# A change to a kernel

A Trainium2 kernel in raw Bass. Each change is traced through the code before it is run; then its result is given, and at the end why.

## The inputs

From the reference program:

~~~python
D_MODEL = 2048
BATCH = 1
SEQ = 256
DEPTH = 1
F32 = jnp.float32
CHUNK = 64
N_META = 16
N_MIXERS = 3
CONV_WIDTH = 31
MLA_HEADS = D_MODEL // 128
MLA_Q_LORA = D_MODEL // 4
MLA_KV_LORA = D_MODEL // 8
MLA_NOPE = 128
MLA_ROPE = 64
MLA_V = 128
ROPE_THETA = 10000.0
Q_BLOCK = 128
HGRN_HEAD_DIM = 128
HGRN_HEADS = D_MODEL // HGRN_HEAD_DIM
HGRN_BLOCK = 16
N_EXPERTS = 32
N_GROUPS = 4
EXPERTS_PER_GROUP = N_EXPERTS // N_GROUPS
TOP_K = 2
EXPERT_FF = D_MODEL // 4
MOE_BLOCK = 256
DEEPNORM_ALPHA = (2 * DEPTH) ** 0.25
DEEPNORM_BETA = (8 * DEPTH) ** -0.25
N_CONV_LAYERS = len(range(0, DEPTH, N_MIXERS))
N_MLA_LAYERS = len(range(1, DEPTH, N_MIXERS))
N_HGRN_LAYERS = len(range(2, DEPTH, N_MIXERS))
LN_EPS = 1e-5
RMS_EPS = 1e-6
kernel_name = 'hybrid_chunk_causal_conv_mla_hgrn2_moe'
~~~

The reference program's inputs, by name, type and shape:

~~~text
x: float32 [1, 256, 2048]
meta_tokens: float32 [16, 2048]
ln_mix_g: float32 [1, 2048]
ln_mix_b: float32 [1, 2048]
ln_ffn_g: float32 [1, 2048]
ln_ffn_b: float32 [1, 2048]
conv_pw1_w: float32 [1, 2048, 4096]
conv_pw1_b: float32 [1, 4096]
conv_dw_w: float32 [1, 31, 2048]
conv_dw_b: float32 [1, 2048]
conv_ln_g: float32 [1, 2048]
conv_ln_b: float32 [1, 2048]
conv_pw2_w: float32 [1, 2048, 2048]
conv_pw2_b: float32 [1, 2048]
mla_wdq: float32 [0, 2048, 512]
mla_q_norm_g: float32 [0, 512]
mla_wuq: float32 [0, 512, 3072]
mla_wdkv: float32 [0, 2048, 320]
mla_kv_norm_g: float32 [0, 256]
mla_wukv: float32 [0, 256, 4096]
mla_wo: float32 [0, 2048, 2048]
hgrn_w_in: float32 [0, 2048, 8192]
hgrn_lb_logits: float32 [1, 2048]
hgrn_norm_g: float32 [0, 128]
hgrn_wo: float32 [0, 2048, 2048]
router_w: float32 [2048, 32]
router_b: float32 [32]
moe_w_gate: float32 [1, 32, 2048, 512]
moe_w_up: float32 [1, 32, 2048, 512]
moe_w_down: float32 [1, 32, 512, 2048]
~~~

## The kernel

This version passes the check below. Parts that the changes do not touch are left out, as marked.

~~~python
import concourse.bass as bass
from concourse import mybir
from concourse.bass import ds
from contextlib import ExitStack
D = 2048
SEQ = 256
META = 16
LEN = META + SEQ
TAPS = 31
E = 32
GROUPS = 4
PER = E // GROUPS
FF = 512
P = 128
KT = D // P
TT = SEQ // P
SLOTS = 64
BLOCKS = SEQ // SLOTS
ALPHA = 2.0 ** 0.25
LN_EPS = 1e-5
PAD = TAPS - 1 - META
PAR = 5 + TAPS
# ... lines 23 to 25 left out
W1_CHUNKS = 2 * KT
W_CHUNKS = W1_CHUNKS + KT
QUAD = 4
QUADS = E // QUAD
PW2_LEAD = 2
MID_QUAD = 4
N_CONSTS = 9
# ... lines 33 to 38 stand in the diff
AFTER_LOGITS = 24
TERMS = 17
PAIR_OF = (0, 1, 2, 1)
# ... lines 42 to 48 stand in the diff
    f32r = mybir.dt.float32r
    ALU, ACT, AX = mybir.AluOpType, mybir.ActivationFunctionType, mybir.AxisListType
    ctx = ExitStack()
    with ctx:
        def sb(name, shape, dt=f32):
            return ctx.enter_context(nc.sbuf_tensor(name, shape, dt))
        def sem(name):
            return ctx.enter_context(nc.semaphore(name))
# ... lines 57 to 65 left out
        s_hi = xT_r[:, :, 0:SEQ]
        xT = ring_xT[:, RING * 2048:RING * 2048 + KT * LEN].rearrange("p (k t) -> p k t", t=LEN)
        squares = xT[:, :, 0:SEQ]
        hT = xT[:, :, 0:SEQ]
        s_lo = under("s_lo", [P, KT, SEQ])
        conv = sb("conv", [P, KT, SEQ])
# ... lines 72 to 76 left out
        h_lo_all = sb("h_lo_all", [P, 2, D])
        gain, bias = (conv[:, 8 * a:8 * a + 8, :].rearrange("p k t -> p (k t)") for a in range(2))
        gain_cols, bias_cols = sb("gain_cols", [P, KT]), sb("bias_cols", [P, KT])
        gain_k, bias_k = sb("gain_k", [P, KT]), sb("bias_k", [P, KT])
        row_sums = sb("row_sums", [P, 2, E])
        offset = sb("offset", [P, TT, E])
        par = sb("par", [P, KT * PAR])
        glu_sig = sb("glu_sig", [P, 2, LEN])
        u = sb("u", [P, 2, PAD + LEN])
        terms_r = under("terms_r", [P, TERMS, SEQ])
# ... lines 87 to 92 stand in the diff
        ident = sb("ident", [P, P])
        ident_alpha = sb("ident_alpha", [P, P])
        b2_cols = sb("b2_cols", [P, KT])
        b2_parts = sb("b2_parts", [P, 2, KT], f32r)
        ones_r = sb("ones_r", [P, P], f32r)
        before = sb("before", [P, P], bf16)
        ones_b = sb("ones_b", [P, P], bf16)
        rw = sb("rw", [P, KT * E])
        logit_parts = glu_sig[:, 0, 0:SEQ]
# ... lines 102 to 134 left out
        xgT = conv[:, :, :].rearrange("p k (i s) -> p k i s", i=QUAD)
# ... lines 136 to 140 left out
        midT = par[:, 0:256].rearrange("p (c s) -> p c s", c=2)
        result = ring[:, 0:TT, :]
        wd_end = wd.rearrange("e (f p) n -> e p f n", p=P)
        ps = ctx.enter_context(nc.psum_tensor("ps", [P, 8, 512], f32))
        def running(j):
            bank = 7 - j % 2
            return ps[:, bank, 0:SEQ], ps[:, bank, SEQ:2 * SEQ]
        def products_of(j):
            return terms[:, SUMMED * (j % 2):SUMMED * (j % 2) + SUMMED, :]
        ps_sums = ps[:, 0, SEQ:SEQ + 2 * E]
        ps_raw = ps[:, 6, 0:TT * E].rearrange("p (t e) -> p t e", t=TT)
        ps_score, ps_hot, ps_rank0 = (ps[:, 7, a * TT * E:(a + 1) * TT * E].rearrange("p (t e) -> p t e", t=TT)
                                      for a in range(3))
        small = 3 * TT * E
        gscore, gmark = (ps[:, 7, small + a * TT * GROUPS:small + (a + 1) * TT * GROUPS]
# ... lines 156 to 162 stand in the diff
        ROWS_BANK = (4, 6)
        ROWS_AT = (64, 96)
        ps_gu, ps_mid, ps_pT = ps[:, 0, :], ps[:, 1, 0:256], ps[:, 1, 256:512]
        ps_y, ps_x, ps_add = ps[:, 2:4, :], ps[:, 4:6, :], ps[:, 6:8, :]
        arrived = [sem(f"arrived{s}") for s in range(RING)]
        arrived_odd, arrived_h = sem("arrived_odd"), sem("arrived_h")
# ... lines 169 to 184 left out
        made = sem("made")
        begun = sem("begun")
        taps = sem("taps")
        pool_terms = sem("pool_terms")
        pooled = sem("pooled")
        sums = sem("sums")
        kept = sem("kept")
        ones_r_s = sem("ones_r_s")
        b2_hi, b2_lo, b2_rows_s = sem("b2_hi"), sem("b2_lo"), sem("b2_rows_in")
# ... lines 194 to 199 stand in the diff
        root_made = sem("root_made")
        pool_steps = sem("pool_steps")
        scaled = sem("scaled")
        silu_c = sem("silu_c")
        pw2 = sem("pw2")
# ... lines 205 to 245 left out
        def wait(eng, s, value):
            if isinstance(value, int) and value <= 0:
                return
            eng.wait_ge(s, value)
        w1_v = w1.rearrange("(p k) n -> p k n", k=KT)
        DVE_LOWS = (1,)
        def piece(c, q):
            size = KT // PIECES[c]
            return slice(q * size, (q + 1) * size)
        def by_rows(chunk):
            return chunk.rearrange("p (k n) -> p k n", k=KT)
        def first_rounded(eng, c, q):
            if q < PIECES[c] - 1:
                eng.wait_ge(w_first_hi[c], q + 1)
            else:
                eng.wait_ge(w_hi, c + 1)
        def low_made(eng, n):
            if isinstance(n, int) and n <= max(DVE_LOWS):
                if n in DVE_LOWS:
                    eng.wait_ge(w_lo_dve, DVE_LOWS.index(n) + 1)
                else:
                    eng.wait_ge(w_lo, n + 1 - sum(m < n for m in DVE_LOWS))
            else:
                eng.wait_ge(w_lo, n + 1 - len(DVE_LOWS))
# ... lines 270 to 278 left out
        LOADS = [("gate", 0, 0), ("up", 0, 2), ("gate", 1, 4), ("up", 1, 6), ("down", 0, 8), ("down", 1, 10)]
        def landed_before(s):
            return W_CHUNKS // RAW if s < RAW else 0
        def chunk_used(eng, s, items):
            if not (isinstance(items, int) and items <= 0):
# ... lines 284 to 289 stand in the diff
            return n_is(n, 1) or n_is(n, 2)
        def normed_in(k):
            return [a <= k < b for a, b in NORMED].index(True)
        def n_is_first(n):
            return isinstance(n, int) and n == 0
# ... lines 295 to 299 left out
        def load_quads(eng):
            eng.wait_ge(pairs_s, 1)
            return eng.value_load(quads_i[0:1, 0:1], min_val=QUADS, max_val=BLOCKS * QUADS)
        def load_last(eng):
            return eng.value_load(quads_i[0:1, 1:2], min_val=QUADS - 1, max_val=BLOCKS * QUADS - 1)
        def load_late(eng):
            return eng.value_load(quads_i[0:1, 3:4], min_val=MID_QUAD, max_val=(BLOCKS - 1) * QUADS + MID_QUAD)
        def load_late_adds(eng):
            return eng.value_load(quads_i[0:1, 4:5], min_val=16 * MID_QUAD - 8,
                                  max_val=16 * ((BLOCKS - 1) * QUADS + MID_QUAD) - 8)
        def load_last_adds(eng):
            return eng.value_load(quads_i[0:1, 2:3], min_val=16 * (QUADS - 1) - 8, max_val=16 * (BLOCKS * QUADS - 1) - 8)
        @block.sync
        def _(sp):
# ... lines 314 to 321 left out
            def pw1_chunks(i, xT_v=None):
                for c in range(8):
                    col = (c % 2) * D + (4 * i + c // 2) * P
                    if xT_v is not None and c < 2:
                        first_pieces(c, col, xT_v)
                        continue
# ... lines 328 to 331 left out
                    if xT_v is not None and c == 2:
                        sp.dma_start(par[:, :], par_in).then_inc(par_s, 16)
# ... lines 334 to 345 left out
            for dst, src in ((gain_k, ln1_g), (bias_k, ln1_b)):
                sp.dma_start(dst[:, :].rearrange("p (g c) -> p g c", g=2),
                             src.rearrange("o (g p c) -> p (o g) c", g=2, c=8)).then_inc(cols_s, 16)
# ... lines 349 to 356 left out
            sp.wait_ge(w_used, W1_CHUNKS)
# ... lines 358 to 378 left out
            def second_in_halves(e):
                for half in range(2):
# ... lines 381 to 384 left out
                    for w_v, slot in ((wg_v, 0), (wu_v, 2)):
                        src = w_v[ds(e, 1), 0, :, :].rearrange("o p n -> (o p) n")
                        sp.dma_start(ring[:, slot + half, :], src[:, half * 2048:(half + 1) * 2048]
                                     ).then_inc(arrived[slot + half], 16)
            def expert_chunks(n, e, q, after=None, own=False, ends=False):
# ... lines 390 to 396 left out
                for kind, a, s in LOADS:
# ... lines 398 to 410 left out
                    src = w_v[ds(e, 1), a, :, :].rearrange("o p n -> (o p) n")
# ... lines 412 to 428 left out
                    sp.dma_start(ring[:, s:s + 2, :].rearrange("p a n -> p (a n)"), src).then_inc(arrived[s], 16)
# ... lines 430 to 438 left out
            last = load_last(sp)
# ... lines 440 to 448 left out
            sp.wait_ge(freed[UP_END], QUAD * last + QUAD)
# ... lines 450 to 457 left out
        def _(pool):
            n_marks = [0]
            def mark(ins):
                n_marks[0] += 1
                ins.then_inc(marks, 1)
                pool.wait_ge(marks, n_marks[0])
            def const(ins):
                ins.then_inc(consts, 1)
# ... lines 466 to 487 left out
            def pool_sum(tile, j):
                part = products_of(j)
                last = isinstance(tile, int) and tile == KT - 1
# ... lines 491 to 494 left out
                nc.gpsimd.tensor_tensor(part[:, 0, :], part[:, 0, :], part[:, 1, :], ALU.add
                                        ).then_inc(pool_steps if last else pooled, 1)
# ... lines 497 to 508 left out
            def shift_tiles(a, b):
# ... lines 510 to 512 left out
                nc.gpsimd.tensor_tensor(part, part, shift.rearrange("p (o t) -> p o t", o=1)
                                        .broadcast_to([P, b - a, SEQ]), ALU.subtract).then_inc(centred, 1)
            def inverse_root(count, dst, var):
                pool.wait_ge(var_ready, count)
                nc.gpsimd.tensor_tensor(dst, var, minus_half[:, 0:dst.shape[1]], ALU.pow).then_inc(root_made, 1)
# ... lines 518 to 536 left out
            for n in range(W1_CHUNKS + 2, W_CHUNKS):
# ... lines 538 to 541 left out
            for n in range(4):
                t, g = n % 2, n // 2
                part = slice(8 * g, 8 * g + 8)
# ... lines 545 to 548 left out
            for n in range(4):
                t, g = n % 2, n // 2
                part = slice(8 * g, 8 * g + 8)
                nc.gpsimd.tensor_tensor(by_k(t, g), h_hi[:, t, part, :].bitcast(f32), h_lo[:, t, part, :].bitcast(f32),
                                        ALU.add).then_inc(h_sum, 1)
            inverse_root(1 + TT, rstd[:, :], mv[:, :, 1])
            pool.wait_ge(bias2_s, 16)
            for c in range(4):
                cols = slice(c * 512, (c + 1) * 512)
                pool.wait_ge(scaled_r, c + 1)
                nc.gpsimd.tensor_tensor(result[:, 1, cols], result[:, 1, cols], bias[:, cols], ALU.add
                                        ).then_inc(out_pool, 1)
        @block.scalar
        def _(act):
            def preload(func):
                act.preload_act_table(func)
            def high(n, c):
                act.wait_ge(arrived[raw_slot(c)], 16 * (n - c) // RAW + 16 * (c // RAW) + 16)
                wait(act, w_used, n - PARTS + 1)
                nc.scalar.activation(ring_r[:, hi_slot(c), :], ring[:, raw_slot(c), :], ACT.Copy
                                     ).then_inc(w_hi, 1)
            preload(ACT.Sigmoid)
            for c in range(2):
                for q in range(PIECES[c]):
                    ks, last = piece(c, q), q == PIECES[c] - 1
                    if c == 0:
                        act.wait_ge(xT_in_s[q], 16)
                        nc.scalar.activation(x_hi[:, ks, :], xT[:, ks, :], ACT.Copy).then_inc(x_hi_s, 1)
                    act.wait_ge(arrived[raw_slot(c)] if last else w_first_in[c][q], 16)
                    nc.scalar.activation(by_rows(ring_r[:, hi_slot(c), :])[:, ks, :],
                                         by_rows(ring[:, raw_slot(c), :])[:, ks, :], ACT.Copy
                                         ).then_inc(w_hi if last else w_first_hi[c], 1)
            for n in range(2, PARTS):
                high(n, n)
# ... lines 583 to 588 stand in the diff
                    last = isinstance(tile, int) and tile == KT - 1
                    at = tile * PAR
                    first = isinstance(tile, int) and tile == 0
                    def gate():
                        act.wait_ge(w_used, 2 * tile + 2)
                        wait(act, made, tile - 1)
                        nc.scalar.activation(glu_sig[:, j % 2, :], ps[:, 2 * PAIR_OF[j] + 1, 0:LEN], ACT.Sigmoid,
                                             bias=par[:, ds(at + 1, 1)]).then_inc(glu_s, 1)
                    if first:
                        gate()
                    elif isinstance(i, int) and j == 0:
                        gate()
# ... lines 601 to 607 stand in the diff
                    if not last and not first:
# ... lines 609 to 615 stand in the diff
                            ins = nc.scalar.activation(running(j)[m], u[:, j % 2, k:k + SEQ], ACT.Identity,
# ... lines 617 to 623 stand in the diff
                                                   scale=par[:, ds(at + 5 + k, 1)])
                    ins.then_inc(pool_terms, 1)
                    if first:
                        for m in range(2):
                            high(m + PARTS, m + PARTS)
                    if isinstance(tile, int) and 0 < tile <= SHIFT_TILES:
                        keep_before(i, j)
            def keep_before(i, j):
                tile = 4 * i + j - 1
                act.wait_ge(taps, tile * TILE_OPS + TILE_OPS)
                nc.scalar.activation(conv[:, ds(tile, 1), :].rearrange("p o t -> p (o t)"),
                                     running((j + 3) % 4)[1], ACT.Copy).then_inc(kept, 1)
            gates_of(0)
            act.wait_ge(consts, N_CONSTS)
            nc.scalar.activation(ones_r[:, :], ones[:, :], ACT.Copy).then_inc(ones_r_s, 1)
            gates_of(1)
# ... lines 640 to 655 stand in the diff
            nc.scalar.activation(newton, rstd_c, ACT.Square).then_inc(root_2, 1)
            nc.scalar.activation(minus_root, rstd_c, ACT.Copy, scale=-0.5).then_inc(root_2, 1)
            preload(ACT.Silu)
            for k in range(KT):
                if k == NORMED[-1][0]:
                    high(W1_CHUNKS + PARTS, PARTS)
                act.wait_ge(scaled, normed_in(k) + 1)
                nc.scalar.activation(conv[:, k, :], conv[:, k, :], ACT.Silu,
                                     scale=par[:, k * PAR + 3:k * PAR + 4],
                                     bias=par[:, k * PAR + 4:k * PAR + 5]).then_inc(silu_c, 1)
            act.wait_ge(cols_s, 64)
            for w, cols in enumerate((gain_k, bias_k)):
                nc.scalar.activation(ln_parts[:, w, 0, :], cols[:, :], ACT.Copy).then_inc(ln_hi, 1)
            for n in range(W1_CHUNKS + PARTS + 1, W_CHUNKS):
                high(n, n)
            preload(ACT.Sigmoid)
            for n in range(4, 4 * TT):
# ... lines 673 to 676 left out
                nc.scalar.activation(h[:, n // 4, n % 4 * 512:(n % 4 + 1) * 512], ps[:, n, :], ACT.Copy
                                     ).then_inc(raw_1, 1)
            for n in range(4):
                t, half = n // 2, n % 2
                act.wait_ge(hT_ps, n + 1)
                nc.scalar.activation(hT[:, 8 * half:8 * half + 8, t * P:(t + 1) * P],
                                     ps[:, 4 * t + 2 * half:4 * t + 2 * half + 2, :]
                                     .rearrange("p b (k c) -> p (b k) c", c=P), ACT.Copy).then_inc(hT_sb, 1)
            act.wait_ge(logits, 1)
            nc.scalar.activation(logit_parts[:, 0:P], ps[:, 0, 0:P], ACT.Copy).then_inc(logit_sb, 1)
            def high_rows(n):
                t, g = n % 2, n // 2
                act.wait_ge(normed, t + 1)
                nc.scalar.activation(h_hi[:, t, 8 * g:8 * g + 8, :], by_k(t, g), ACT.Copy).then_inc(h_hi_s, 1)
# ... lines 691 to 696 left out
            preload(ACT.Silu)
            def copy_x(i):
                chunk_used(act, UP_END, QUAD * i)
                for b in range(8):
                    act.wait_ge(x_ps, 8 * i + b + 1)
                    for k in (2 * b, 2 * b + 1):
                        ins = nc.scalar.activation(xgT[:, k, :, :].rearrange("p i s -> p (i s)"),
                                                   ps_x[:, b % 2, k % 2 * 256:(k % 2 + 1) * 256], ACT.Identity,
                                                   scale=gain_k[:, k:k + 1], bias=bias_k[:, k:k + 1])
                    ins.then_inc(x_sb, 1)
# ... lines 707 to 728 left out
            last = load_last(act)
# ... lines 730 to 737 left out
            act.wait_ge(add_ps, 16 * last + 8)
            for c in range(4):
# ... lines 740 to 742 left out
                if c == 1:
                    act.wait_ge(gain2_s, 16)
                    act.wait_ge(pT_sb, 2 * last + 2)
# ... lines 746 to 750 left out
            nc.scalar.activation(ps_gain[:, 2, :], gain[:, 2 * 512:3 * 512], ACT.Copy).then_inc(gain_ps, 1)
            act.wait_ge(rstd_2, 1)
            for c in range(4):
                act.wait_ge(centred_g, c + 1)
                part = result[:, 1, c * 512:(c + 1) * 512]
                nc.scalar.activation(part, part, ACT.Copy, scale=rstd[:, 1:2]).then_inc(scaled_r, 1)
        @block.vector
        def _(dve):
            n_step, n_root = [0], [0]
            def done(ins):
                n_step[0] += 1
                ins.then_inc(step, 1)
# ... lines 763 to 768 left out
            def refine(root, var, tmp, signal=None):
                done(nc.vector.tensor_tensor(tmp, root, root, ALU.mult))
                done(nc.vector.tensor_tensor(tmp, tmp, var, ALU.mult))
                done(nc.vector.tensor_scalar(tmp, tmp, -0.5, 1.5, ALU.mult, ALU.add))
                ins = nc.vector.tensor_tensor(root, root, tmp, ALU.mult)
                if signal is None:
                    done(ins)
                else:
                    ins.then_inc(signal, 1)
# ... lines 778 to 790 left out
            def make_u(tile):
                j = tile % 4
                dve.wait_ge(glu_s, tile + 1)
                nc.vector.scalar_tensor_tensor(
                    out=u[:, tile % 2, PAD:PAD + LEN], in0=ps[:, 2 * PAIR_OF[j], 0:LEN],
                    scalar=par[:, tile * PAR:tile * PAR + 1], in1=glu_sig[:, tile % 2, :],
                    op0=ALU.add, op1=ALU.mult).then_inc(made, 1)
            def conv_tile(tile):
# ... lines 799 to 808 stand in the diff
                                                   scalar=par[:, at + 5 + k:at + 6 + k], in1=dst,
                                                   op0=ALU.mult, op1=ALU.add).then_inc(taps, 1)
                if tile + 1 < KT:
# ... lines 812 to 822 stand in the diff
                if tile >= SHIFT_TILES:
                    dve.wait_ge(shifted, 1)
                    nc.vector.tensor_tensor(conv[:, tile, :], sums_ab[1], shift, ALU.subtract).then_inc(taps, 1)
                elif tile == 0:
                    nc.vector.tensor_copy(total_c, sums_ab[1]).then_inc(taps, 1)
                else:
                    nc.vector.tensor_tensor(total_c, sums_ab[1], total_c, ALU.add).then_inc(taps, 1)
# ... lines 830 to 832 left out
            def over_tiles(row, a, b):
                return row.rearrange("p (o t) -> p o t", o=1).broadcast_to([P, b - a, SEQ])
            def centre_tiles(c):
                a, b = NORMED[c]
                dve.wait_ge(centred, len(SHIFTED))
                part = conv[:, a:b, :]
                done(nc.vector.tensor_tensor(part, part, over_tiles(mean_sb, a, b), ALU.subtract))
            def scale_tiles(c):
                a, b = NORMED[c]
                part = conv[:, a:b, :]
                nc.vector.tensor_tensor(part, part, over_tiles(rstd_c, a, b), ALU.mult).then_inc(scaled, 1)
            def split_tiles(c):
                a, b = NORMED[c]
                dve.wait_ge(silu_c, b)
                nc.vector.tensor_copy(s_hi[:, a:b, :], conv[:, a:b, :]).then_inc(s_hi_s, 1)
                dve.wait_ge(s_hi_s, c + 1)
                nc.vector.tensor_tensor(s_lo[:, a:b, :], conv[:, a:b, :], s_hi[:, a:b, :].bitcast(f32),
                                        ALU.subtract).then_inc(s_lo_s, 1)
            dve.wait_ge(sums, 1)
            done(nc.vector.tensor_copy(mean_sb, ps_mean))
            done(nc.vector.tensor_tensor(newton, ps_mean, mean_sb, ALU.mult))
            dve.wait_ge(sums, 2)
            nc.vector.scalar_tensor_tensor(out=var_c, in0=ps_var, scalar=LN_EPS, in1=newton,
                                           op0=ALU.add, op1=ALU.subtract).then_inc(var_in, 1)
# ... lines 857 to 859 left out
            done(nc.vector.tensor_tensor(newton, newton, var_c, ALU.mult))
            dve.wait_ge(root_2, 2)
            done(nc.vector.scalar_tensor_tensor(out=rstd_c, in0=newton, scalar=-3.0, in1=minus_root,
                                                op0=ALU.add, op1=ALU.mult))
# ... lines 864 to 874 left out
            for cols, dst in ((bias_cols, bias_rw.rearrange("p (k e) -> p k e", e=E)), (gain_cols, rw_k)):
                nc.vector.tensor_tensor(dst, rw_k, cols[:, :].rearrange("p (k o) -> p k o", o=1)
                                        .broadcast_to([P, KT, E]), ALU.mult).then_inc(scaled_rw, 1)
            dve.wait_ge(scaled_rw, 2)
            for a, part in enumerate((bias_rw, rw[:, :])):
                nc.vector.tensor_reduce(row_sums[:, a, :], part.rearrange("p (k e) -> p e k", e=E), AX.X,
                                        ALU.add).then_inc(rows_sum_in, 1)
# ... lines 882 to 885 left out
            def norm_stats(t):
                for c in range(4 if t == 0 else 0):
                    cols = slice(c * 512, (c + 1) * 512)
                    dve.wait_ge(pw2, c + 1)
                    nc.vector.scalar_tensor_tensor(out=h[:, 0, cols], in0=h[:, 0, cols], scalar=ALPHA, in1=ps[:, c, :],
                                                   op0=ALU.mult, op1=ALU.add).then_inc(raw_0, 1)
                for c in range(4):
                    dve.wait_ge((raw_0, raw_1)[t], c + 1)
                    ins = nc.vector.bn_stats(stats[:, t, c, :], h[:, t, c * 512:(c + 1) * 512])
                done(ins)
                done(nc.vector.bn_aggr(mv[:, t, :], stats[:, t, :, :].rearrange("p c s -> p (c s)")))
                nc.vector.tensor_scalar(mv[:, t, 1:2], mv[:, t, 1:2], LN_EPS, None, ALU.add).then_inc(var_ready, 1)
# ... lines 898 to 902 left out
            def normalise(t):
                dve.wait_ge(hT_ps, 2 + 2 * t)
                nc.vector.tensor_scalar(h[:, t, :], h[:, t, :], mv[:, t, 0:1], rstd[:, t:t + 1],
                                        ALU.subtract, ALU.mult).then_inc(normed, 1)
# ... lines 907 to 920 left out
            for t in range(TT):
                ins = nc.vector.scalar_tensor_tensor(out=ps_raw[:, t, :], in0=ps_raw[:, t, :], scalar=rstd[:, t:t + 1],
                                                     in1=offset[:, t, :], op0=ALU.mult, op1=ALU.add)
            ins.then_inc(logit_sum, 1)
# ... lines 925 to 929 left out
            for t in range(TT):
                for g in range(GROUPS):
                    ins = nc.vector.max(top8[:, t, g, :], sel[:, t, g * PER:(g + 1) * PER])
# ... lines 933 to 943 left out
            for t in range(TT):
                ins = nc.vector.tensor_tensor(
# ... lines 946 to 954 left out
            for k in range(2):
                ins = nc.vector.tensor_tensor((ps_hot, hot[:, 1, :, :])[k], no_b,
# ... lines 957 to 980 left out
            for b in range(1, BLOCKS):
                ins = nc.vector.tensor_scalar(more[:, b:b + 1], most[:, :], float(b * SLOTS), float(QUADS),
# ... lines 983 to 991 left out
            for k in range(2):
                for t in range(TT):
                    nc.vector.tensor_tensor_reduce(out=picked[:, :], in0=score[:, t, :], in1=hot[:, k, t, :],
                                                   scale=1.0, scalar=0.0, op0=ALU.mult, op1=ALU.add,
# ... lines 996 to 1000 left out
            for k in range(2):
                ins = nc.vector.tensor_tensor(gates[:, k, :], gates[:, k, :], gsum[:, :], ALU.mult)
# ... lines 1003 to 1008 left out
            def add_rows(adds, banks, skip_last=False):
                for k in banks:
# ... lines 1011 to 1014 left out
                    nc.vector.tensor_tensor(part, part, ps_add[:, k % 2, :], ALU.add).then_inc(added, 1)
            def scale_rows(half):
# ... lines 1017 to 1021 left out
                nc.vector.scalar_tensor_tensor(out=part, in0=part, scalar=ALPHA, in1=gain_1,
                                               op0=ALU.mult, op1=ALU.mult).then_inc(total_0, 1)
                dve.wait_ge(total_0, 2 * half + 1)
                nc.vector.scalar_tensor_tensor(out=part, in0=bias_1, scalar=ALPHA, in1=part,
                                               op0=ALU.mult, op1=ALU.add).then_inc(total_0, 1)
                dve.wait_ge(total_0, 2 * half + 2)
            def quad(i, ends=False, adds=None):
# ... lines 1029 to 1032 left out
                nc.vector.tensor_tensor(
                    pick_w[:, :, :, :], pick[:, :, :, :].bitcast(f32),
                    weight[:, :, ds(expert_of(QUAD * i), QUAD)].rearrange("p t (i o) -> p t i o", o=1)
                    .broadcast_to([P, TT, QUAD, SLOTS]), ALU.mult).then_inc(weighted, 1)
                if not ends:
                    pick_slots(i + 1)
                for q in range(QUAD):
# ... lines 1040 to 1047 left out
                    nc.vector.tensor_tensor(mid, act_sb, ps_gu[:, up:up + 256], ALU.mult).then_inc(mid_done, 1)
# ... lines 1049 to 1077 left out
            last = load_last(dve)
# ... lines 1079 to 1092 left out
            def end_add(c):
# ... lines 1094 to 1099 left out
                for t in range(TT):
                    if c < 3:
                        dve.wait_ge(added, adds - 2 + 2 * c + t + 1)
                    ins = nc.vector.bn_stats(stats[:, t, c, :], h[:, t, cols] if c < 3 else ps_end[:, t, :])
# ... lines 1104 to 1112 left out
            for t in range(TT):
                ins = nc.vector.bn_aggr(mv[:, t, :], stats[:, t, :, :].rearrange("p c s -> p (c s)"))
            done(ins)
            nc.vector.tensor_scalar(mv[:, :, 1], mv[:, :, 1], LN_EPS, None, ALU.add).then_inc(var_ready, 1)
            def centre(t, c):
                cols = slice(c * 512, (c + 1) * 512)
                src, by = (h[:, t, cols], ps_gain[:, c, :]) if c < 3 else (ps_end[:, t, :], gain[:, cols])
# ... lines 1120 to 1133 left out
            for c in range(5):
                if c < 4:
                    centre(0, c).then_inc(centred_0, 1)
                if c > 0:
                    cols = slice((c - 1) * 512, c * 512)
                    dve.wait_ge(centred_0, c)
                    nc.vector.scalar_tensor_tensor(out=result[:, 0, cols], in0=ps[:, SCALED_BANK[c - 1], :],
                                                   scalar=rstd[:, 0:1], in1=bias[:, cols],
                                                   op0=ALU.mult, op1=ALU.add).then_inc(out_dve, 1)
        @block.tensor
        def _(pe):
# ... lines 1145 to 1159 left out
            def pw1_part(n, c, bank, part, ks):
# ... lines 1161 to 1166 left out
                for k in ks:
                    mm = nc.tensor.matmul(ps[:, bank, 0:LEN], w[:, k, :], x_part[:, k, :],
                                          start=(part == 0 and k == 0), stop=(part == 2 and k == KT - 1))
                return mm
            def shift_mean():
                pe.wait_ge(consts, N_CONSTS)
                pe.wait_ge(made, 3)
                pe.wait_ge(glu_s, 3)
                pe.wait_ge(taps, SHIFT_TILES * TILE_OPS)
                nc.tensor.matmul(ps_shift, mean_w[:, :], total_c, start=True, stop=True).then_inc(shift_ps, 1)
            def pw1_pass(i, begin=0, shift_at=None):
                for c in range(begin, 8):
# ... lines 1179 to 1184 left out
                    if c % 2 == 0:
                        wait(pe, made, 4 * before_i + before_j + 1)
# ... lines 1187 to 1192 left out
            for _ in range(WARM):
                nc.tensor.matmul(ps[:, 7, 0:P], ones[:, :], ones[:, :], start=True, stop=True)
            for q in range(PIECES[0]):
                for part in range(3):
                    mm = pw1_piece(0, q, part)
                if q < PIECES[0] - 1:
                    for _ in range(WARM_PIECE):
                        nc.tensor.matmul(ps[:, 7, 0:P], ones[:, :], ones[:, :], start=True, stop=True)
# ... lines 1201 to 1205 left out
            pw1_pass(1, shift_at=4)
            with pe.Fori(2, KT // 4) as i:
                pw1_pass(i)
            def prime_bias(bank):
                nc.tensor.matmul(ps[:, bank, :], ones_r[0:2, :], b2_rows[:, bank % 4 * 512:(bank % 4 + 1) * 512],
                                 start=True, stop=False)
# ... lines 1212 to 1245 stand in the diff
            for bank in (4, 5):
                prime_bias(bank)
                mm = prime_x(bank)
            mm.then_inc(primed, 1)
            def pw2_part(t, k):
                n = W1_CHUNKS + k
# ... lines 1252 to 1254 left out
                for at, (part, nb) in enumerate(order):
# ... lines 1256 to 1263 left out
                    if k == KT - 1 and part == 2 and at < len(order) - (1 if t == 1 else 0):
                        mm.then_inc(pw2, 1)
                return mm
            for step_k in range(KT + PW2_LEAD):
                if step_k < KT:
                    k = step_k
                    pe.wait_ge(s_hi_s, normed_in(k) + 1)
                    pe.wait_ge(w_hi, W1_CHUNKS + k + 1)
                    pw2_part(0, k)
                if step_k == KT:
                    pe.wait_ge(raw_0, 1)
                    pe.wait_ge(rows_sum_in, 2)
                    nc.tensor.matmul(ps_sums, ones[:, :], row_sums[:, :, :].rearrange("p a e -> p (a e)"),
# ... lines 1277 to 1280 left out
            def keep_clock(count):
                for _ in range(count):
                    mm = nc.tensor.matmul(ps[:, 3, 0:P], ones[:, :], ones[:, :], start=True, stop=True)
                return mm
            pe.wait_ge(sums_sb, 1)
            for t in range(TT):
                for k in range(KT):
                    if k % 4 == 0:
                        pe.wait_ge((raw_0, raw_1)[t], k // 4 + 1)
                    mm = nc.tensor.transpose(ps[:, 4 * t + k // 4, (k % 4) * P:(k % 4 + 1) * P],
                                             h[:, t, k * P:(k + 1) * P], ident[:, :])
# ... lines 1292 to 1335 left out
            def combine(rows, pairs, adds, banks):
                pe.wait_ge(y_sb[0], rows)
                pe.wait_ge(y_sb[1], rows)
# ... lines 1339 to 1344 left out
            def combine_last(rows, pairs, adds, banks):
                pe.wait_ge(y_sb[0], rows)
                pe.wait_ge(y_sb[1], rows)
                pe.wait_ge(pT_sb, pairs)
                for k in banks:
                    t, cb = k // 4, k % 4
                    if cb == 3:
                        dst = ps_end[:, t, :]
                    else:
                        dst = ps_add[:, k % 2, :]
# ... lines 1355 to 1385 left out
            def quad(i, ends=False, adds=None):
                if adds is None:
                    adds = 16 * i - 8 if not ends else last_adds
                for q in range(QUAD):
# ... lines 1390 to 1464 left out
                    for c in range(2):
                        src = mid[:, c * P:(c + 1) * P] if ends and q == QUAD - 1 else mid[:, c::2]
# ... lines 1467 to 1505 left out
            last = load_last(pe)
# ... lines 1507 to 1515 left out
def kernel(**inputs):
# ... lines 1517 to 1522 left out
    tiles = [inp["conv_pw1_b"][0][:D].reshape(KT, P), inp["conv_pw1_b"][0][D:].reshape(KT, P),
             inp["conv_dw_b"][0].reshape(KT, P), inp["conv_ln_g"][0].reshape(KT, P), inp["conv_ln_b"][0].reshape(KT, P)]
    tiles += [tap.reshape(KT, P) for tap in inp["conv_dw_w"][0]]
    par = np.stack(tiles, axis=0).transpose(2, 1, 0).reshape(P, KT * PAR)
# ... lines 1527 to 1541 left out
~~~

## The check

Each version is built for the chip and then run in the instruction-level simulator with its race detector on. The run must end, and the outputs must be finite and agree with the reference within bounds. A version can fail by a data race, a semaphore race, a deadlock, NaN or inf, wrong values, a read of memory that it has not written, or a refusal by the build. The simulator fills memory that was never written with NaN and refuses most reads of bytes that still belong to an earlier tile.

## Change 1, to the kernel above

~~~diff
--- before.py
+++ after.py
@@ -33,6 +33,8 @@
 BEGUN = 2
 SUMMED = 4
 DVE_TAPS = TAPS - BEGUN - SUMMED
+LAST_PE = 10
+LAST_DVE = TAPS - SUMMED - LAST_PE
 WARM = 16
 PIECES = (4, 2)
 WARM_PIECE = 2
@@ -42,7 +44,9 @@
 TILE_OPS = DVE_TAPS + 3
 SHIFT_TILES = 4
 SHIFTED = ((0, 4),)
-SQUARED = ((4, 8), (8, 12), (12, 14), (14, 15), (0, 4), (15, 16))
+SQUARED = ((4, 8), (8, 12), (12, 14), (0, 4), (14, 15), (15, 16))
+SQUARED_FIRST = 2
+QUARTER = 32
 NORMED = ((0, 1), (1, 2), (2, 4), (4, 8), (8, 12), (12, 16))
 def build(nc, xT_in, x_in, par_in, w1, w2, b2, ln1_g, ln1_b, ln2_g, ln2_b, rw_in, rb_in, wg, wu, wd, out):
     f32, bf16, u32, i32 = mybir.dt.float32, mybir.dt.bfloat16, mybir.dt.uint32, mybir.dt.int32
@@ -87,6 +91,8 @@
         terms = sb("terms", [P, TERMS, SEQ])
         mean_sb, rstd_c, var_c, newton = (terms[:, m, :] for m in range(TERMS - 4, TERMS))
         minus_root, total_c, shift = (terms[:, m, :] for m in range(TERMS - 7, TERMS - 4))
+        quarter_mean, quarter_sq = terms[:, 8, :], terms[:, 9, :]
+        diag = h_lo_all[:, 0, 256:256 + LAST_PE * P].rearrange("p (m c) -> p m c", c=P)
         minus_half = sb("minus_half", [P, TT])
         ones = sb("ones", [P, P])
         mean_w = sb("mean_w", [P, P])
@@ -156,7 +162,8 @@
                          .rearrange("p (t g) -> p t g", t=TT) for a in range(2))
         gfirst = ps[:, 7, small + 2 * TT * GROUPS:small + 2 * TT * GROUPS + TT]
         best_f = ps[:, 7, small + 32:small + 32 + 2 * TT].rearrange("p (t k) -> p t k", t=TT)
-        ps_shift, ps_mean, ps_var = ps[:, 5, 0:SEQ], ps[:, 5, 0:SEQ], ps[:, 4, 0:SEQ]
+        ps_shift, ps_mean, ps_var = ps[:, 5, 0:SEQ], ps[:, 5, 0:SEQ], ps[:, 4, SEQ:2 * SEQ]
+        ps_quarter_mean, ps_quarter_sq, ps_taps = ps[:, 5, 0:SEQ], ps[:, 4, 0:SEQ], ps[:, 5, SEQ:2 * SEQ]
         ps_end = ps[:, 4:6, :]
         ps_gain = ps[:, 0:3, :]
         SCALED_BANK = (6, 7, 3, 4)
@@ -194,6 +201,8 @@
         shift_ps, shifted = sem("shift_ps"), sem("shifted")
         centred = sem("centred")
         squared = sem("squared")
+        diag_s, taps_ps = sem("diag_s"), sem("taps_ps")
+        quarters_ps, quarters_sb = sem("quarters_ps"), sem("quarters_sb")
         var_in = sem("var_in")
         root, root_2 = sem("root"), sem("root_2")
         var_ready = sem("var_ready")
@@ -284,6 +293,8 @@
                 eng.wait_ge(freed[s], items)
         def last_use(kind, s):
             return s // 4 * 4 + 3 if kind != "down" else s + 1
+        def conv_ready(eng, k):
+            eng.wait_ge(taps, k * TILE_OPS + (TILE_OPS if k < KT - 1 else LAST_DVE + 3))
         def n_is(n, value):
             return isinstance(n, int) and n == value
         def in_halves(n):
@@ -583,6 +594,13 @@
             act.wait_ge(b2_s, 16)
             nc.scalar.activation(b2_parts[:, 0, :], b2_cols[:, :], ACT.Copy).then_inc(b2_hi, 1)
             act.wait_ge(par_s, 16)
+            def square(c):
+                a, b = SQUARED[c]
+                if (a, b) in SHIFTED:
+                    act.wait_ge(centred, SHIFTED.index((a, b)) + 1)
+                else:
+                    conv_ready(act, b - 1)
+                nc.scalar.activation(squares[:, a:b, :], conv[:, a:b, :], ACT.Square).then_inc(squared, 1)
             def gates_of(i):
                 for j in range(4):
                     tile = 4 * i + j
@@ -601,7 +619,16 @@
                         high(2 * tile + PARTS, 2 * j + PARTS)
                     else:
                         high(2 * tile + PARTS, 2 * j + PARTS)
+                        if last:
+                            for m in range(LAST_PE):
+                                k = LAST_DVE + m
+                                ins = nc.scalar.activation(diag[:, m, :], ident[:, :], ACT.Copy,
+                                                           scale=par[:, at + 5 + k:at + 6 + k])
+                            ins.then_inc(diag_s, 1)
                         gate()
+                        if last:
+                            for c in range(SQUARED_FIRST):
+                                square(c)
                         if isinstance(i, int) and tile == SHIFT_TILES + 1:
                             act.wait_ge(shift_ps, 1)
                             nc.scalar.activation(shift, ps_shift, ACT.Copy, scale=KT / SHIFT_TILES).then_inc(shifted, 1)
@@ -609,7 +636,7 @@
                         high(2 * tile + 1 + PARTS, 2 * j + 1 + PARTS)
                     act.wait_ge(made, tile + 1)
                     wait(act, taps, (tile - 1) * TILE_OPS)
-                    for m in range(BEGUN):
+                    for m in range(0 if last else BEGUN):
                         k = DVE_TAPS + m
                         tap = par[:, ds(at + 5 + k, 1)]
                         if m == 0:
@@ -617,7 +644,8 @@
                                                        scale=tap, bias=par[:, ds(at + 2, 1)])
                         else:
                             ins = nc.scalar.activation(running(j)[m], u[:, j % 2, k:k + SEQ], ACT.Copy, scale=tap)
-                    ins.then_inc(begun, 1)
+                    if not last:
+                        ins.then_inc(begun, 1)
                     for m in range(SUMMED):
                         k = DVE_TAPS + BEGUN + m
                         ins = nc.scalar.activation(products_of(j)[:, m, :], u[:, j % 2, k:k + SEQ], ACT.Copy,
@@ -640,16 +668,15 @@
             with act.Fori(2, KT // 4 - 1) as i:
                 gates_of(i)
             gates_of(KT // 4 - 1)
-            for c, (a, b) in enumerate(SQUARED):
-                if (a, b) in SHIFTED:
-                    act.wait_ge(centred, SHIFTED.index((a, b)) + 1)
-                else:
-                    act.wait_ge(taps, (b - 1) * TILE_OPS + DVE_TAPS + (3 if b < KT else 2))
-                nc.scalar.activation(squares[:, a:b, :], conv[:, a:b, :], ACT.Square).then_inc(squared, 1)
-                if c == 2:
-                    high(W1_CHUNKS + 3, 3)
-                if c == len(SQUARED) - 2:
-                    preload(ACT.Abs_reciprocal_sqrt)
+            for c in range(SQUARED_FIRST, len(SQUARED) - 1):
+                square(c)
+            act.wait_ge(quarters_ps, 1)
+            nc.scalar.activation(quarter_mean, ps_quarter_mean, ACT.Copy, scale=1.0 / QUARTER).then_inc(quarters_sb, 1)
+            high(W1_CHUNKS + 3, 3)
+            act.wait_ge(quarters_ps, 2)
+            nc.scalar.activation(quarter_sq, ps_quarter_sq, ACT.Copy, scale=1.0 / QUARTER).then_inc(quarters_sb, 1)
+            square(len(SQUARED) - 1)
+            preload(ACT.Abs_reciprocal_sqrt)
             act.wait_ge(var_in, 1)
             nc.scalar.activation(rstd_c, var_c, ACT.Abs_reciprocal_sqrt).then_inc(root, 1)
             act.wait_ge(root, 1)
@@ -799,10 +826,18 @@
                 at = tile * PAR
                 count = tile * TILE_OPS
                 sums_ab = running(tile % 4)
+                last = tile == KT - 1
+                n_taps = LAST_DVE if last else DVE_TAPS
                 dve.wait_ge(made, tile + 1)
-                dve.wait_ge(begun, tile + 1)
-                for k in range(DVE_TAPS):
+                if not last:
+                    dve.wait_ge(begun, tile + 1)
+                for k in range(n_taps):
                     dst = sums_ab[k % 2]
+                    if last and k < 2:
+                        nc.vector.tensor_scalar(dst, u[:, tile % 2, k:k + SEQ], par[:, at + 5 + k:at + 6 + k],
+                                                par[:, at + 2:at + 3] if k == 0 else 0.0, ALU.mult, ALU.add
+                                                ).then_inc(taps, 1)
+                        continue
                     if k > 1:
                         dve.wait_ge(taps, count + k - 1)
                     nc.vector.scalar_tensor_tensor(out=dst, in0=u[:, tile % 2, k:k + SEQ],
@@ -812,11 +847,14 @@
                     make_u(tile + 1)
                 rest = products_of(tile)[:, 0, :]
                 dve.wait_ge(pooled, tile + 1)
-                dve.wait_ge(taps, count + DVE_TAPS)
+                dve.wait_ge(taps, count + n_taps)
                 nc.vector.tensor_tensor(rest, sums_ab[0], rest, ALU.add).then_inc(taps, 1)
-                dve.wait_ge(taps, count + DVE_TAPS + 1)
-                if tile == KT - 1:
-                    nc.vector.tensor_tensor(conv[:, tile, :], sums_ab[1], rest, ALU.add).then_inc(taps, 1)
+                dve.wait_ge(taps, count + n_taps + 1)
+                if last:
+                    nc.vector.tensor_tensor(rest, sums_ab[1], rest, ALU.add).then_inc(taps, 1)
+                    dve.wait_ge(taps, count + n_taps + 2)
+                    dve.wait_ge(taps_ps, 1)
+                    nc.vector.tensor_tensor(conv[:, tile, :], ps_taps, rest, ALU.add).then_inc(taps, 1)
                     return
                 nc.vector.tensor_tensor(sums_ab[1], sums_ab[1], rest, ALU.add).then_inc(taps, 1)
                 dve.wait_ge(taps, count + DVE_TAPS + 2)
@@ -1212,34 +1250,48 @@
             def prime_x(bank):
                 return nc.tensor.matmul(ps[:, bank, :], ident_alpha[:, :],
                                         h[:, bank // 4, bank % 4 * 512:(bank % 4 + 1) * 512], start=False, stop=False)
-            def squares_part(c):
-                pe.wait_ge(squared, c + 1)
-                for k in range(*SQUARED[c]):
-                    mm = nc.tensor.matmul(ps_var, mean_w[:, :], squares[:, k, :], start=(k == SQUARED[0][0]),
-                                          stop=(k == KT - 1))
+            def quarter_sum(dst, src, tiles):
+                for at, k in enumerate(tiles):
+                    rows = slice(QUARTER * (at % 4), QUARTER * (at % 4) + QUARTER)
+                    mm = nc.tensor.matmul(dst[rows, :], ones[:, 0:QUARTER], src[:, k, :], start=(at < 4),
+                                          stop=(at >= len(tiles) - 4))
                 return mm
-            def mean_part(k):
-                pe.wait_ge(taps, k * TILE_OPS + DVE_TAPS + (3 if k < KT - 1 else 2))
-                return nc.tensor.matmul(ps_mean, mean_w[:, :], conv[:, k, :], start=(k == SHIFT_TILES),
-                                        stop=(k == KT - 1))
+            def last_taps():
+                pe.wait_ge(made, KT)
+                pe.wait_ge(diag_s, 1)
+                for m in range(LAST_PE):
+                    k = LAST_DVE + m
+                    mm = nc.tensor.matmul(ps_taps, diag[:, m, :], u[:, (KT - 1) % 2, k:k + SEQ], start=(m == 0),
+                                          stop=(m == LAST_PE - 1))
+                mm.then_inc(taps_ps, 1)
+            def fold(dst, src, start=False, stop=False):
+                return nc.tensor.matmul(dst, mean_w[:, :], src, start=start, stop=stop)
             pe.wait_ge(consts, N_CONSTS)
             pe.wait_ge(made, KT - 1)
             pe.wait_ge(b2_rows_s, 32)
             pe.wait_ge(ones_r_s, 1)
+            conv_ready(pe, KT - 3)
+            quarter_sum(ps_quarter_mean, conv, range(SHIFT_TILES, KT - 2)).then_inc(quarters_ps, 1)
             for bank in range(2):
                 prime_bias(bank)
-            for k in range(SHIFT_TILES, KT - 1):
-                mean_part(k)
-            pe.wait_ge(made, KT)
+            last_taps()
             for bank in range(2, 4):
                 prime_bias(bank)
-            for c in range(5):
-                squares_part(c)
+            pe.wait_ge(squared, len(SQUARED) - 1)
+            quarter_sum(ps_quarter_sq, squares, range(KT - 1)).then_inc(quarters_ps, 1)
             pe.wait_ge(x_s, 16)
             prime_bias(7)
             prime_x(7)
-            mean_part(KT - 1).then_inc(sums, 1)
-            squares_part(5).then_inc(sums, 1)
+            pe.wait_ge(quarters_sb, 1)
+            fold(ps_mean, quarter_mean, start=True)
+            conv_ready(pe, KT - 2)
+            fold(ps_mean, conv[:, KT - 2, :])
+            pe.wait_ge(quarters_sb, 2)
+            fold(ps_var, quarter_sq, start=True)
+            conv_ready(pe, KT - 1)
+            fold(ps_mean, conv[:, KT - 1, :], stop=True).then_inc(sums, 1)
+            pe.wait_ge(squared, len(SQUARED))
+            fold(ps_var, squares[:, KT - 1, :], stop=True).then_inc(sums, 1)
             prime_bias(6)
             prime_x(6)
             pe.wait_ge(var_in, 1)
~~~

### Trace

1. Hunks in order.
- Constants LAST_PE=10, LAST_DVE=31-4-10=17. SQUARED is reordered; SQUARED_FIRST=2, QUARTER=32.
- New SBUF names: quarter_mean and quarter_sq (terms rows 8, 9), diag (h_lo_all row 0, columns 256:1536).
- PSUM: ps_var moves to bank 4 columns 256:512; ps_quarter_sq is bank 4 columns 0:256; ps_quarter_mean is bank 5 columns 0:256, as is ps_mean; ps_taps is bank 5 columns 256:512.
- Semaphores diag_s, taps_ps, quarters_ps, quarters_sb; helper conv_ready on taps.
- Scalar: square(), diag, two early squares, no begun work for tile 15, two quarter copies.
- Vector: tile 15 runs 17 taps and adds ps_taps.
- Tensor: quarter_sum, last_taps, fold replace mean_part and squares_part.

2. Tap cover for tile 15. Vector takes 0..16. PE takes k = 17+m, m=0..9, so 17..26. The products take DVE_TAPS+BEGUN+m = 25+2+m, so 27..30. All 31 are covered once. The bias that the skipped begun loop supplied comes from `par[:, at + 2:at + 3] if k == 0`.

3. Counts on taps. TILE_OPS is 28. Tile 15 starts at 420: 17 taps, rest (+1), rest again (+1), conv (+1), giving 440. conv_ready(15) waits 420+17+3 = 440. For k=2 the wait is 421, which covers k=0 into sums_ab[0]; for k=16 it is 435, covering k=14. The adds wait 437, 438 and 439. These counts agree.

4. Does dropping the shift subtraction matter for tile 15? The old last branch also wrote sums_ab[1]+rest with no subtraction, and pool_sum has its own `last` case, partly left out. The sum gains only ps_taps, so that arrangement is untouched.

5. The `begun` semaphore: tile 15 neither increments nor waits. Tiles 0..14 stay paired. In the Fori, i is 2 and the tiles are 8..11, so `last` is False. For i=3, j=3 the code takes the else branch, so diag is made.

6. diag: `ident` is scaled per partition by the tap, after the scalar queue's wait for consts. diag[:, m] is then diagonal, and diag.T @ u is the tap product. ACT's `.then_inc(diag_s, 1)` sits on the tenth copy; PE waits on it and on made 16 before reading u[:, 1]. Other users of h_lo_all's row 0 at this time are in left-out lines.

7. Early squares. square(0) waits taps 224, square(1) 336; both need only tiles up to 11, whose begun and products were issued earlier on ACT. The gate precedes them, so make_u(15) is not held. No cycle. squares lies on xT, and so does x_lo, which the pw1 matmuls read up to the last chunk; they are finished by then because tile 15's gate waits `w_used` 32.

8. quarter_sum over tiles 4..13: at=0..9; starts for at 0..3 in the four quadrants; stops at 6, 7, 8, 9, the last use of quadrants 2, 3, 0, 1. Squares over 15 tiles: stops at 11..14, quadrants 3, 0, 1, 2. Per the Trainium skill's PSUM page, first_mm clears the bank only in the quadrants written, so the four groups are independent. Outputs at partitions 0/32/64/96 are legal column tiles.

9. Values. Each row of a quadrant holds that class's sum; the copy divides by 32; mean_w over 128 rows restores the total. Mean: 4..13 folded, then 14 and 15; squares: 0..14, then 15. No tile is missed.

10. Progress. PE waits squared 5: ACT reaches square(4) needing taps of tile 14 and, for square(3), Pool's `centred`, but not tile 15's conv. ACT waits quarters_ps 1 and 2, both issued before PE waits quarters_sb. Vector's taps_ps comes from last_taps, needing made 16 and diag_s. It finishes.

11. Banks 4 and 5 at first use. Tile 14 (j=2) uses pair 2, banks 4 and 5; PE waits made 15, which follows its gate and make_u. Tile 15 uses banks 2 and 3; prime_bias(2) and (3) follow made 16 in last_taps. Closed. Bank 7 (tile 14's running) is primed after squared 5, hence after tile 14.

12. Bank 4: ACT reads ps_quarter_sq; PE's next write there is fold(ps_var, start=True), behind `pe.wait_ge(quarters_sb, 2)`. Ordered.

13. Bank 5, ACT against PE. ACT runs `nc.scalar.activation(quarter_mean, ps_quarter_mean, ...)` after quarters_ps 1. PE, after raising quarters_ps to 1, issues prime_bias(0), prime_bias(1) and last_taps, ten matmuls into bank 5 columns 256:512 over all 128 partitions. Does anything order them? last_taps waits made 16 and diag_s, both before the copy on ACT. The copy's waits are quarters_ps 1, taps for tile 14 and centred; none follows taps_ps. quarters_sb is waited on by PE only later. So a PE write and a ScalarE read of the same bank and quadrants are unordered. The PSUM page says this collides even at disjoint columns.

14. Bank 5, Vector against PE. Vector's `conv[:, tile, :], ps_taps, rest` reads bank 5 after taps_ps 1, at the end of tile 15. PE, after quarters_sb 1, runs `fold(ps_mean, quarter_mean, start=True)`, and after conv_ready(14) folds conv 14, both into bank 5. PE waits conv_ready(15) only before the third fold. The first two have no order with Vector's read: a second conflict on that bank. The start there clears bits, not ps_taps' data, so values would survive.

15. Operands: tensor_scalar with a pointer and 0.0, and add with one PSUM input, are legal. quarter_mean and quarter_sq do not touch products (rows 0..7) or minus_root (row 10).

16. Weighing. Arithmetic, counts and progress all come out right. The fault is bank 5 shared by ps_taps and the mean, with unordered accesses from ACT/PE (met first) and Vector/PE. Byte ranges are disjoint, so a detector that looks at addresses alone would let it through; one that looks at banks reports a race. The forecast is a data race by PSUM bank.

Verdict before the run: it fails with a data race (chance of passing: 40 in 100).

### Result

The version failed with a data race.

~~~text
PsumBankConflict: PSUM bank conflict (core 0): Activation READ(ps) and the earlier PE WRITE(ps) both use PSUM bank 5, partitions 0-31, and nothing orders them: the earlier instruction is PE instruction #1581 and engine Activation is only synchronized with PE instructions through #1569.
Prior Instruction I-5203 :  PE Matmult out=[dt.float32@ps_set+2816:[[4096, 128], [1, 256]]] in=[dt.float32@u_set+312:[[572, 128], [1, 256]], dt.float32@h_lo_all_set+1408:[[4096, 128], [1, 128]]] start_tensor_calc=False stop_tensor_calc=True tile_size=(128, 128) tile_position=(0, 0)  update:S[taps_ps]++1
Current Instruction I-1259 : ACT Activation wait:S[quarters_ps]>=1 out=[dt.float32@terms_set+2048:[[4352, 128], [1, 256]]] in=[dt.float32@ps_set+2560:[[4096, 128], [1, 256]], 0, 0.03125, 0] func=ActivationFunctionType.Copy  update:S[quarters_sb]++1
~~~

## Trying a fix

Step 13 found this fault. PE #1581 is the tenth matmul of `last_taps`, raising `taps_ps`; I-1259 is the `quarter_mean` copy, which waits for `quarters_ps` 1 and so knows PE only through #1569. `ps_taps` in bank 5 is at fault; leaving that bank also cures step 14.

~~~diff
--- before.py
+++ after.py
@@ -164,5 +164,5 @@
         best_f = ps[:, 7, small + 32:small + 32 + 2 * TT].rearrange("p (t k) -> p t k", t=TT)
         ps_shift, ps_mean, ps_var = ps[:, 5, 0:SEQ], ps[:, 5, 0:SEQ], ps[:, 4, SEQ:2 * SEQ]
-        ps_quarter_mean, ps_quarter_sq, ps_taps = ps[:, 5, 0:SEQ], ps[:, 4, 0:SEQ], ps[:, 5, SEQ:2 * SEQ]
+        ps_quarter_mean, ps_quarter_sq, ps_taps = ps[:, 5, 0:SEQ], ps[:, 4, 0:SEQ], ps[:, 3, 0:SEQ]
         ps_end = ps[:, 4:6, :]
         ps_gain = ps[:, 0:3, :]
@@ -1276,6 +1276,5 @@
                 prime_bias(bank)
             last_taps()
-            for bank in range(2, 4):
-                prime_bias(bank)
+            prime_bias(2)
             pe.wait_ge(squared, len(SQUARED) - 1)
             quarter_sum(ps_quarter_sq, squares, range(KT - 1)).then_inc(quarters_ps, 1)
@@ -1293,4 +1292,5 @@
             pe.wait_ge(squared, len(SQUARED))
             fold(ps_var, squares[:, KT - 1, :], stop=True).then_inc(sums, 1)
+            prime_bias(3)
             prime_bias(6)
             prime_x(6)
~~~

Bank 3 last held tile 15's gate input, whose reader precedes made 16, and `last_taps` waits for that. Vector's read of `ps_taps` is the increment to taps 440, and `prime_bias(3)` now follows `conv_ready(pe, KT - 1)`. Bank 5 then holds only the mean, whose copy precedes the folds through quarters_sb. No count moves. The main risk is a later fault around the reuse of `h_lo_all` or bank 3 in left-out lines. Chance of passing: 82 in 100.

The patched version passed the check.

The pass confirms that no bank conflict remains in the simulator; the patched version was not run on a chip. The patch cures the fault: `ps_taps` leaves bank 5, and the new order, `prime_bias(3)` behind `conv_ready(pe, KT - 1)`, is what bank 3 needs. It gives up only priming bank 3 while Vector still works on tile 15. The printed lines show no further place to mend. The risk named for left-out lines did not show.

## Why change 1 failed

The rule is on the PSUM page of the Trainium skill: two engines may not access one bank and 32-partition quadrant at the same time, even in disjoint columns.

Before the change, bank 5 held only the mean at this stage. Vector read it after `sums` 1, raised by the last mean matmul, and PE's next write there stood behind `var_in`.

On a chip. An actual overlap raises `PSUM_COLLISION` and mostly corrupts the read, by the same page. Whether these two would overlap in time was not run.

The trace in hindsight. The forecast before the run was right, and step 13 decided it: it named exactly the reported pair.

The result settles the doubt in step 16 about the detector: it judges by bank, not by bytes. Step 14's second fault, Vector's read of `ps_taps` against the first two mean folds, was not reported in the failing run. The code supports it, and the patched version does not have it, since that read is now in bank 3 and `prime_bias(3)` follows the wait for tile 15.

Step 9 relied on the value of `mean_w`, which is left out; step 6 left the other users of `h_lo_all` open. The passing run showed no fault in either.

To carry over. When a change puts a new matmul output in the free half of a PSUM bank, list every other engine's access to that bank in the same 32-partition quadrants, and find the semaphore that orders each against the new writes and against the later writes beside it; disjoint columns give no protection.
